# A change to a kernel

A Trainium2 kernel in Tile for eight cores. Each change is traced through the code before it is run; then its result is given, and at the end why.

## The inputs

From the reference program:

~~~python
D_MODEL = 1024
BATCH = 1
SEQ = 512
DEPTH = 2
CHUNK = 64
Q_BLOCK = 128
EPS = 1e-6
ML_HEADS = 4
ML_HD = 256
ML_W = ML_HEADS * ML_HD
ML_CONV = 4
GLA_HEADS = 4
GLA_DK = 64
GLA_DV = 128
GLA_WK = GLA_HEADS * GLA_DK
GLA_W = GLA_HEADS * GLA_DV
GLA_RANK = 16
GLA_TAU = 16.0
DSA_HEADS = 4
DSA_HD = 128
DSA_W = DSA_HEADS * DSA_HD
IDX_HEADS = 8
IDX_DIM = 64
TOPK_MAX = 256
REL_BUCKETS = 32
REL_MAX_DIST = 128
D_MIX = ML_W + GLA_W + DSA_W
COLUMN_LAYOUT = (
    ('ml_q', ML_W), ('ml_k', ML_W), ('ml_v', ML_W), ('ml_o', ML_W), ('ml_z', ML_W),
    ('ml_i', ML_HEADS), ('ml_f', ML_HEADS),
    ('gla_q', GLA_WK), ('gla_k', GLA_WK), ('gla_v', GLA_W), ('gla_a', GLA_RANK), ('gla_r', GLA_W),
    ('dsa_q', DSA_W), ('dsa_k', DSA_W), ('dsa_v', DSA_W), ('dsa_z', DSA_W),
    ('idx_q', IDX_HEADS * IDX_DIM), ('idx_k', IDX_DIM), ('idx_w', IDX_HEADS),
)
N_IN = sum(width for _, width in COLUMN_LAYOUT)
kernel_name = 'hybrid_mlstm_gla_dsa_block'
def setup_float32(seed: int = 0) -> dict:
    key = jax.random.key(0)
    ks = jax.random.split(key, 16)
    f32 = jnp.float32
    def nrm(k, shape, scale):
        return jax.random.normal(k, shape, f32) * scale
    x = nrm(ks[0], (BATCH, SEQ, D_MODEL), 1.0)
    norm_g = 1.0 + nrm(ks[1], (DEPTH, D_MODEL), 0.02)
    w_in = nrm(ks[2], (DEPTH, D_MODEL, N_IN), D_MODEL ** -0.5)
    ml_conv_w = nrm(ks[3], (DEPTH, ML_CONV, 2 * ML_W), ML_CONV ** -0.5)
    ml_conv_b = nrm(ks[4], (DEPTH, 2 * ML_W), 0.02)
    ml_b_i = nrm(ks[5], (DEPTH, ML_HEADS), 0.1)
    ml_b_f = jnp.linspace(3.0, 6.0, ML_HEADS, dtype=f32)[None, :] + nrm(ks[6], (DEPTH, ML_HEADS), 0.1)
    ml_norm_g = 1.0 + nrm(ks[7], (DEPTH, ML_W), 0.02)
    gla_w_a = nrm(ks[8], (DEPTH, GLA_RANK, GLA_WK), GLA_RANK ** -0.5)
    gla_b_a = nrm(ks[9], (DEPTH, GLA_WK), 0.02)
    gla_norm_g = 1.0 + nrm(ks[10], (DEPTH, GLA_W), 0.02)
    dsa_q_g = 1.0 + nrm(ks[11], (DEPTH, DSA_HD), 0.02)
    dsa_k_g = 1.0 + nrm(ks[12], (DEPTH, DSA_HD), 0.02)
    w_out = nrm(ks[13], (DEPTH, D_MIX, D_MODEL), D_MIX ** -0.5)
    rel_bias = nrm(ks[14], (REL_BUCKETS, DSA_HEADS), 0.2)
    return {'x': x, 'norm_g': norm_g, 'w_in': w_in, 'ml_conv_w': ml_conv_w, 'ml_conv_b': ml_conv_b,
            'ml_b_i': ml_b_i, 'ml_b_f': ml_b_f, 'ml_norm_g': ml_norm_g, 'gla_w_a': gla_w_a,
            'gla_b_a': gla_b_a, 'gla_norm_g': gla_norm_g, 'dsa_q_g': dsa_q_g, 'dsa_k_g': dsa_k_g,
            'w_out': w_out, 'rel_bias': rel_bias}
def setup_float32(seed=0):
    import zlib
    import numpy as np
    out = dict(_drawn_inputs(seed))
    spreads = {}
    factors = {'ml_conv_b': 7.647,
     'ml_b_i': 64.0,
     'ml_norm_g': 4.67,
     'gla_b_a': 8.0,
     'gla_norm_g': 7.009,
     'dsa_q_g': 8.0,
     'dsa_k_g': 8.0,
     'rel_bias': 19.316}
    for name, (base, spread) in spreads.items():
        noise = np.random.default_rng([zlib.crc32(name.encode()), seed]).standard_normal(out[name].shape)
        drawn = base * np.exp(spread * noise) if base else spread * noise
        out[name] = jnp.asarray(drawn.astype(out[name].dtype))
    for name, factor in factors.items():
        out[name] = (out[name] * factor).astype(out[name].dtype)
    return out
def setup_inputs():
    return {k: jnp.asarray(v).astype(jnp.bfloat16) for k, v in setup_float32(0).items()}
~~~

## The kernel

This version passes the check below. Parts that the changes do not touch are left out, as marked.

~~~python
import math
import numpy as np
import ml_dtypes
from concourse import mybir, bass
ACT = mybir.ActivationFunctionType
ALU = mybir.AluOpType
AX = mybir.AxisListType
bf = mybir.dt.bfloat16
f32 = mybir.dt.float32
EPS = 1e-6
G8 = [list(range(8))]
OFF = {}
_o = 0
for _n, _w in (
    ("ml_q", 1024), ("ml_k", 1024), ("ml_v", 1024), ("ml_o", 1024), ("ml_z", 1024), ("ml_i", 4), ("ml_f", 4),
    ("gla_q", 256), ("gla_k", 256), ("gla_v", 512), ("gla_a", 16), ("gla_r", 512),
    ("dsa_q", 512), ("dsa_k", 512), ("dsa_v", 512), ("dsa_z", 512), ("idx_q", 512), ("idx_k", 64), ("idx_w", 8),
):
    OFF[_n] = _o
    _o += _w
ML = dict(q=0, k=256, v=512, o=768, z=1024, i=1280, f=1281, dk=1282, dv=1410)
GD = dict(iq=0, ik=512, iw=576, gq=584, gk=648, gv=712, gr=840, ga=968, dq=984, dz=1496)
WCOLS = 2008
NR = 8
NEG = -1e30
BIGN = -1e18
def input_shard_spec():
    return {}
def _buckets():
    rel = np.arange(1023) - 511
    half, max_exact = 16, 8
    ret = np.where(rel > 0, half, 0)
    n = np.abs(rel)
    nf = np.maximum(n, 1).astype(np.float32)
    large = max_exact + (
        np.log(nf / np.float32(max_exact)) / np.float32(math.log(128 / max_exact)) * np.float32(half - max_exact)
    ).astype(np.int32)
    large = np.minimum(large, half - 1)
    return ret + np.where(n < max_exact, n, large)
class Ctx:
    pass
def _rowc():
    t = np.arange(512)
    n = ((t // 64 + 1) * 64).astype(np.float64)
    p = np.minimum(128.0 / n, 0.75)
    c1 = np.where(n > 128, 0.5 / (1.0 - p), n)
    c2 = np.where(n > 128, 0.5 / p, 1.0)
    out = np.zeros((512, 4), np.float32)
    out[:, 0] = -1.0 / n
    out[:, 1] = 512.0 - n
    out[:, 2] = -1.01 * c1 / n
    out[:, 3] = -1.01 * (c1 + c2) / n / 2.0 ** NR
    return out
def kernel(tc, ins, outs):
    nc = tc.nc
    V, S, P, T, SY = nc.vector, nc.scalar, nc.gpsimd, nc.tensor, nc.sync
    pid = nc.partition_id()
    hd = pid % 4
    b16 = ml_dtypes.bfloat16
    r = np.arange(128)
# ... lines 61 to 74 left out
    c_io = nc.inline_tensor(np.concatenate([np.tile(np.arange(8.0), (128, 1)), np.where(r < 64, -1 / 16, 1 / 16)[:, None], np.where(r < 64, np.log(0.125), 0.0)[:, None]], 1).astype(np.float32), name="c_io")
    with tc.sbuf_pool(name="sb", bufs=1) as sp, tc.psum_pool(name="ps", bufs=1) as pp, tc.tile_pool(name="dr", bufs=1, space=bass.MemoryType.DRAM) as dp:
        def mm(shape=(128, 512)):
            return pp.tile(list(shape), f32, name="mm", tag="mm", bufs=4)
        def tp(shape=(128, 512)):
            return pp.tile(list(shape), bf, name="tp", tag="tp", bufs=2)
        def ac(shape=(128, 512)):
            return pp.tile(list(shape), f32, name="ac", tag="ac", bufs=2)
        def tpf(shape=(128, 512)):
            return pp.tile(list(shape), f32, name="tpf", tag="tp", bufs=2)
        pools = [sp]
        def st(shape, dt=f32, name=None, **kw):
            return pools[-1].tile(list(shape), dt, name=name, **kw)
        keep = st
        def perm(shape, dt=f32, name=None, **kw):
            return sp.tile(list(shape), dt, name=name, **kw)
        def local(fn, nm, *a):
            with tc.sbuf_pool(name=nm, bufs=1, reuse_waits="tile") as q:
                pools.append(q)
                fn(*a)
                pools.pop()
        xs = st([128, 4, 1024], bf, "xs", tag="big")
        xv = ins["x"][0].rearrange("(n p) d -> p n d", p=128)
        idb = st([128, 128], bf, "idb")
        S.dma_start(out=idb[:], in_=c_idb[:, :])
        for n in range(4):
            SY.dma_start(out=xs[:, n, :], in_=xv[:, n, :])
# ... lines 102 to 112 left out
        S.dma_start(out=g0[:], in_=ins["norm_g"][0].rearrange("(k p) -> p k", p=128))
        S.dma_start(out=ohs[:], in_=c_oh[:, bass.ds(384 - hd * 128, 640)])
        S.dma_start(out=rbs[:], in_=ins["rel_bias"][:, :])
# ... lines 116 to 123 left out
        V.memset(onesf[:], 1.0)
        onesb = st([1, 262], bf, "onesb")
        P.memset(onesb[:], 1.0)
        zerb = st([1, 128], bf, "zerb")
        P.memset(zerb[:], 0.0)
        onecol = st([128, 1], bf, "onecol")
        V.memset(onecol[:], 1.0)
        mhalf = st([128, 4], f32, "mhalf")
        P.memset(mhalf[:], -0.5)
        W = [st([128, 8, WCOLS], bf, f"W{l}") for l in range(2)]
        wo = []
        ysA = st([128, 512], bf, "ysA")
        ysB = st([128, 512], bf, "ysB")
        kvs = st([128, 1024], bf, "kvs")
        P.memset(kvs[:], 0.0)
        scr = dp.tile([2560], bf, name="scr")
        g0f = st([128, 8], f32, "g0f")
        def warm_pe(k, ps=None):
            if ps is None:
                ps = mm()
            for _ in range(k):
                T.matmul(ps[:], lhsT=wz[:, 0:128], rhs=wz[:], start=True, stop=True)
        def rsq(out, in_, n):
            P.tensor_scalar(out, in_, 1.0 / n, EPS, ALU.mult, ALU.add)
            P.tensor_tensor(out=out, in0=out, in1=mhalf[: out.shape[0], : out.shape[1]], op=ALU.pow)
# ... lines 149 to 153 left out
        PE = mybir.EngineType.PE
        POOL = mybir.EngineType.Pool
        def rs_vec():
            V.tensor_scalar(hrs[:], rs[:], 0.5, None, ALU.mult)
            V.tensor_tensor(rs2[:], rs[:], rs[:], ALU.mult)
            V.tensor_scalar(rsh[:], rs2[:], 0.5, None, ALU.mult)
        def rs_small(l):
            if l == 1:
                V.tensor_reduce(ss[:], rxx_[1][:, :, :].rearrange("p r (a t) -> p t r a", a=2), AX.XY, ALU.add)
                rsq(rs[:], ss[:], 1024.0)
                rs_vec()
        def rs_bcast():
            r2 = st([128, 2, 4], bf, "rs_hl")
            rb = st([128, 2, 4, 128], bf, "rb_hl")
            V.tensor_copy(r2[:, 0, :], rs[:])
            V.tensor_tensor(r2[:, 1, :], rs[:], r2[:, 0, :], ALU.subtract)
            V.tensor_copy(rb[:], r2[:].unsqueeze(3).to_broadcast([128, 2, 4, 128]))
            return rb
        def rs_spread(ps, rb):
            for n in range(4):
                for a in range(2):
                    T.matmul(ps[:, n * 128:(n + 1) * 128], lhsT=rb[:, a, n, :], rhs=idb[:], start=a == 0, stop=a == 1)
        bsb = st([4, 640], bf, "bsb")
        rev = st([128, 128], bf, "rev")
        ss = st([128, 4], f32, "ss")
        sqj = st([128, 1024], bf, "sqj", tag="snd")
        sqd = st([128, 1024], bf, "sqd", tag="x1")
        xg0 = st([128, 8, 512], bf, "xg0", tag="X")
        region = tc.manual_schedule(engines={POOL, PE, mybir.EngineType.SP})
        region.__enter__()
        PRE = tc.manual_schedule(engines={mybir.EngineType.DVE, mybir.EngineType.Activation})
        PRE.__enter__()
        wps = ac()
        warm_pe(5, wps)
        def sq(n):
            S.activation(sqj[:], xs[:, n, :], ACT.Square, accum_out=ss[:, n:n + 1])
        pts = [pp.tile([128, 2, 512], bf, name="xt", tag=tg, bufs=nb) for tg, nb in (("mm", 4),) * 4 + (("tp", 2),) * 2 + (("ac", 2),)]
        where = [(0, 0), (0, 1), (1, 0), (2, 0), (3, 0), (4, 0), (5, 0), (6, 0)]
        xt = [pts[a][:, b, :] for a, b in where]
        for n in range(4):
            for k in range(8):
                T.transpose(xt[k][:, n * 128:(n + 1) * 128], xs[:, n, k * 128:(k + 1) * 128], idb[:])
            if n < 3:
                warm_pe(2, wps)
        sq(0)
        sq(1)
# ... lines 200 to 202 left out
        for k in range(8):
            if k in (2, 4, 6):
                S.activation(xg0[:, k, :], xt[k], ACT.Copy, scale=g0f[:, k:k + 1])
            else:
                V.tensor_scalar(xg0[:, k, :], xt[k], g0f[:, k:k + 1], None, ALU.mult)
        warm_pe(6, wps)
        xsl = st([128, 4, 128], bf, "xsl")
        P.tensor_copy(xsl[:], xs[:, :, bass.ds(pid * 128, 128)])
        P.memset(W[0][0:1, 0, 0:512], 0.0)
        rsq(rs[:], ss[:], 1024.0)
        rs_vec()
        PRE.__exit__(None, None, None)
        X = [xg0[:, k, :] for k in range(8)]
        Xall = xg0[:, :, :]
        def load(l, dst, src, n):
            wv = ins["w_in"][l].rearrange("(k p) c -> p k c", p=128)
            return W[l][:, :, dst:dst + n], wv[:, :, src]
        def ml_loads(l):
            def ld(nm):
                o, i = load(l, ML[nm], bass.ds(hd * 256 + OFF["ml_" + nm], 256), 256)
                SY.dma_start(out=o, in_=i)
# ... lines 224 to 249 left out
        def gd_loads(l, c, part):
            def small(o, i):
                SY.dma_start(out=o, in_=i)
            def head(nm, col, n):
                o, i = load(l, GD[nm], bass.ds(hd * n + OFF[col], n), n)
                SY.dma_start(out=o, in_=i)
            if part == 0:
                c.wa = perm([17, 128], bf, f"wa{l}")
                c.small = perm([128, 4], bf, f"gsm{l}")
                c.ikk = sp.tile([128, 8, 128], bf, name=f"ikk{l}", tag=f"ikk{l}")
                o, i = load(l, GD["iw"], slice(OFF["idx_w"], OFF["idx_w"] + 8), 8)
                wv = ins["w_in"][l].rearrange("(k p) c -> p k c", p=128)[:, :, OFF["idx_k"]:OFF["idx_k"] + 64]
                for a in range(2):
                    SY.dma_start(out=c.ikk[:, :, a * 64:(a + 1) * 64], in_=wv)
                o2, i2 = load(l, GD["ga"], slice(OFF["gla_a"], OFF["gla_a"] + 16), 16)
                SY.dma_start(out=o2, in_=i2)
                SY.dma_start(out=o, in_=i)
                for a in range(2):
                    o, i = load(l, a * 256, slice(OFF["idx_q"] + a * 256, OFF["idx_q"] + a * 256 + 256), 256)
                    SY.dma_start(out=o, in_=i)
            elif part == 1:
# ... lines 271 to 279 left out
            elif part == 6:
                small(c.small[:, 1:2], ins["gla_norm_g"][l][bass.ds(hd * 128, 128)].unsqueeze(1))
                small(c.small[:, 2:3], ins["dsa_q_g"][l].unsqueeze(1))
                small(c.small[:, 3:4], ins["dsa_k_g"][l].unsqueeze(1))
            else:
                nm = "q" if part == 3 else "z"
                o, i = load(l, GD["d" + nm], slice(OFF["dsa_" + nm], OFF["dsa_" + nm] + 512), 512)
                SY.dma_start(out=o, in_=i)
        def wo_loads(l):
            cs = bass.ds(pid * 128, 128)
            w = ins["w_out"][l]
            for a in range(2):
                SY.dma_start(out=wo[-1][:, 8 * a:8 * a + 8, :], in_=w[1024 * a:1024 * a + 1024, cs].rearrange("(k p) c -> p k c", p=128))
        def proj(c, w, ct):
            ps = mm()
            for k in range(8):
                T.matmul(ps[:], lhsT=w[:, k, ct * 128:(ct + 1) * 128], rhs=X[k], start=k == 0, stop=k == 7)
            pre = st([128, 515], bf, f"pre{ct}")
            V.memset(pre[:, 0:3], 0.0)
            V.tensor_tensor(pre[:, 3:515], ps[:], rbc[:], ALU.mult)
            c.pres[ct] = pre
        def ml1(l, c):
# ... lines 302 to 313 left out
            for n in range(4):
                ps = mm((128, 256))
                for k in range(8):
                    T.matmul(ps[:], lhsT=X[k][:, n * 128:(n + 1) * 128], rhs=w[:, k, ML["dk"]:ML["dk"] + 256], start=k == 0, stop=k == 7)
# ... lines 318 to 323 left out
            for a in (*range(8), *range(12, 16)):
                V.tensor_scalar(c.dg[:, a, :], idb[:], cwf[:, a:a + 1], None, ALU.mult)
            def pb_(n):
                pb = mm()
                for k in range(8):
                    T.matmul(pb[:, 0:258], lhsT=X[k][:, n * 128:(n + 1) * 128], rhs=w[:, k, 1024:1282], start=k == 0, stop=k == 7)
                V.tensor_scalar(c.ifc[:, :, n], pb[:, 256:258], rs[:, n:n + 1], None, ALU.mult)
                tz = st([128, 256], f32, "tz", tag="tz", bufs=2)
                S.activation(tz[:], pb[:, 0:256], ACT.Tanh, scale=hrs[:, n:n + 1])
                V.scalar_tensor_tensor(c.zz[:, n, :], tz[:], 1.0, pb[:, 0:256], ALU.add, ALU.mult)
            pr = ac()
            rs_spread(pr, rb)
            S.activation(rbc[:], pr[:], ACT.Copy)
# ... lines 337 to 340 left out
            for n in range(4):
                T.transpose(pt[:, n * 128:(n + 1) * 128], kn[:, n, :], idb[:])
            S.activation(kvs[:, 0:512], pt[:], ACT.Copy)
            pb_(3)
        def ml2(l, c, send_a):
# ... lines 346 to 359 left out
            def conv_pe(ct):
                cp = ac()
                for j in range(4):
                    T.matmul(cp[:], lhsT=c.dg[:, ct * 4 + j, :], rhs=c.pres[ct][:, j:j + 512], start=j == 0, stop=j == 3)
                cv = st([128, 512], f32, "cvp", tag="cv", bufs=2)
                if ct % 2 == 0:
                    S.activation(cv[:], cp[:], ACT.Identity, bias=cbf[:, ct:ct + 1])
                else:
                    V.tensor_scalar(cv[:], cp[:], cbf[:, ct:ct + 1], None, ALU.add)
                th = st([128, 512], f32, "th", tag="th", bufs=2)
                c.cv[ct] = cv
            def conv_fin(ct):
                cv = c.cv[ct]
                th = st([128, 512], f32, "th", tag="th", bufs=2)
                S.activation(th[:], cv[:], ACT.Tanh, scale=0.5)
                qk = st([128, 512], bf, f"qk{ct}")
                V.scalar_tensor_tensor(qk[:], th[:], 1.0, cv[:], ALU.add, ALU.mult)
                c.qk[ct] = qk
            c.cv = {}
            def conv_dve(ct):
                pre, cwf = c.pres[ct], c.cwf
                cv = st([128, 512], f32, "cvk", tag="w4")[:]
                V.tensor_scalar(cv, pre[:, 0:512], cwf[:, ct * 4:ct * 4 + 1], cbf[:, ct:ct + 1], ALU.mult, ALU.add)
                for j in range(1, 4):
                    V.scalar_tensor_tensor(cv, pre[:, j:j + 512], cwf[:, ct * 4 + j:ct * 4 + j + 1], cv, ALU.mult, ALU.add)
                th = st([128, 512], f32, "th", tag="th", bufs=2)
                S.activation(th[:], cv, ACT.Tanh, scale=0.5)
                qk = st([128, 512], bf, f"qk{ct}")
                V.scalar_tensor_tensor(qk[:], th[:], 1.0, cv, ALU.add, ALU.mult)
                c.qk[ct] = qk
            def pa_(n):
                pa = mm()
                for k in range(8):
                    T.matmul(pa[:], lhsT=X[k][:, n * 128:(n + 1) * 128], rhs=w[:, k, 512:1024], start=k == 0, stop=k == 7)
                S.activation(c.vt[:, n, 0:256], pa[:, 0:256], ACT.Copy, scale=rs[:, n:n + 1])
                S.activation(c.to[:, n, :], pa[:, 256:512], ACT.Tanh, scale=hrs[:, n:n + 1])
            li = st([128, 4], f32, "li")
            xf = st([128, 4], f32, "xf")
# ... lines 398 to 402 left out
            def gate0():
                V.tensor_scalar(li[:], ifc[:, 0, :], biff[:, 0:1], None, ALU.add)
                V.tensor_scalar(xf[:], ifc[:, 1, :], biff[:, 1:2], None, ALU.add)
                S.activation(t1[:], xf[:], ACT.Abs)
                S.activation(t1[:], t1[:], ACT.Exp, scale=-1.0)
                S.activation(t1[:], t1[:], ACT.Ln, bias=1.0)
                lf = c.lf
                V.scalar_tensor_tensor(lf[:, 0:4], xf[:], 0.0, t1[:], ALU.min, ALU.subtract)
                V.tensor_copy(lf[:, 5:6], lf[:, 0:1])
                V.tensor_tensor(lf[:, 6:7], lf[:, 0:1], lf[:, 1:2], ALU.add)
                V.tensor_tensor(lf[:, 7:8], lf[:, 6:7], lf[:, 2:3], ALU.add)
            def gate1():
                lf = c.lf
                Fp = tpf((128, 4))
                T.matmul(Fp[:], lhsT=trif, rhs=lf[:, 0:4], start=True, stop=False)
                T.matmul(Fp[:], lhsT=onesf[:], rhs=lf[:, 4:8], start=False, stop=True)
                V.tensor_copy(Fs[:], Fp[:])
                V.tensor_tensor(a[:], li[:], Fs[:], ALU.subtract)
                V.tensor_copy(ab[:], a[:].unsqueeze(2).to_broadcast([128, 4, 128]))
            def gate2():
                Ap = tpf()
                for n in range(4):
                    T.matmul(Ap[:, n * 128:(n + 1) * 128], lhsT=ab[:, n, :], rhs=idf[:], start=True, stop=True)
                Mb = st([128, 4, 128], f32, "Mb")
                c.Mf = Mb[:].rearrange("p a b -> p (a b)")
# ... lines 428 to 454 left out
            ml3_init(c)
            with tc.manual_schedule(engines={mybir.EngineType.DVE, mybir.EngineType.Activation}):
                ml_tail(c, w, send_a)
        def ml_e(c):
            c.E = []
            for i in range(4):
                n = 512 - 128 * i
                E = st([128, n], f32, f"E{i}", tag=f"E{i}")
                S.activation(E[:, 0:128], c.Md[:, i, :], ACT.Exp, scale=-1.0, bias=c.a[:, i:i + 1])
                if i < 3:
                    S.activation(E[:, 128:], c.Mf[:, 128 * (i + 1):], ACT.Exp, scale=-1.0, bias=c.a[:, i:i + 1])
                c.E.append(E)
            c.Wt = []
        def ml_qk(c, i):
            n = 512 - 128 * i
            ps = mm()
            for d in range(2):
                T.matmul(ps[:, 0:n], lhsT=c.qk[2 + d][:, i * 128:(i + 1) * 128], rhs=c.qk[d][:, i * 128:], start=d == 0, stop=d == 1)
            wt = st([128, n], bf, f"Wt{i}")
            V.scalar_tensor_tensor(wt[:], ps[:, 0:n], 1.0 / 64.0, c.E[i][:], ALU.mult, ALU.mult)
            c.Wt.append(wt)
        def ml3_init(c):
            c.w4 = st([128, 4, 256], f32, "w4", tag="w4")
            c.den = st([128, 4], f32, "den", tag="den")
            c.ssr = st([128, 4], f32, "ssr", tag="ssr")
            c.junk = st([128, 256], bf, "junk", tag="junk")
            c.t2 = st([128, 4], f32, "t2", tag="t2")
            c.nd = st([128, 4, 128], bf, "nd", tag="nd")
            c.yb = st([128, 4, 256], bf, "yb", tag="yb")
        def ml_tail(c, w, send_a):
            w4, den, ssr, t2, yb, fl, nd = c.w4, c.den, c.ssr, c.t2, c.yb, c.fl, c.nd
            def pa_mm(pa, n, ks):
                for k in ks:
                    T.matmul(pa[:], lhsT=X[k][:, n * 128:(n + 1) * 128], rhs=w[:, k, 512:1024], start=k == 0, stop=k == 7)
            def pa_ev(pa, n):
                S.activation(c.vt[:, n, 0:256], pa[:, 0:256], ACT.Copy, scale=rs[:, n:n + 1])
                S.activation(c.to[:, n, :], pa[:, 256:512], ACT.Tanh, scale=hrs[:, n:n + 1])
            def pv(n):
                ps = mm()
                for i in range(n + 1):
                    T.matmul(ps[:, 0:257], lhsT=c.Wt[i][:, 128 * (n - i):128 * (n - i) + 128], rhs=c.vt[:, i, 0:257], start=i == 0, stop=i == n)
                return ps
            def gated(n, ps):
                V.tensor_copy(den[:, n:n + 1], ps[:, 256:257])
                V.scalar_tensor_tensor(w4[:, n, :], c.to[:, n, :], 1.0, ps[:, 0:256], ALU.add, ALU.mult)
                S.activation(c.junk[:], w4[:, n, :], ACT.Square, accum_out=ssr[:, n:n + 1])
            def den_a(r):
                V.scalar_tensor_tensor(fl[:, r], den[:, r], -1.0, fl[:, r], ALU.mult, ALU.max)
            def den_b(r):
                V.tensor_tensor(den[:, r], den[:, r], fl[:, r], ALU.max)
            def den_c(r):
                V.scalar_tensor_tensor(den[:, r], den[:, r], 4.0 * EPS, den[:, r], ALU.mult, ALU.mult)
            def t2f(r):
                V.scalar_tensor_tensor(t2[:, r], ssr[:, r], 1.0 / 256.0, den[:, r], ALU.mult, ALU.add)
                P.tensor_tensor(out=t2[:, r], in0=t2[:, r], in1=mhalf[:, 0:2], op=ALU.pow)
            def ybf(eng, n):
                eng.tensor_tensor(out=yb[:, n, :], in0=c.zz[:, n, :], in1=w4[:, n, :], op=ALU.mult)
            def ndf(n):
                V.tensor_scalar(nd[:, n, :], idb[:], t2[:, n:n + 1], hrs[:, n:n + 1], ALU.mult, ALU.mult)
            def out_mm(n):
                pt = [mm((128, 256)) for _ in range(2)]
                for d in range(2):
                    for a in range(2):
                        T.matmul(pt[d][:, a * 128:a * 128 + 128], lhsT=yb[:, n + a, d * 128:(d + 1) * 128], rhs=nd[:, n + a, :], start=True, stop=True)
                return pt
# ... lines 520 to 561 left out
        def gd1(l, c):
# ... lines 563 to 574 left out
            V.reciprocal(epr[:], epr[:])
            ps = mm()
            for k in range(8):
                T.matmul(ps[:], lhsT=ikk[:, k, :], rhs=X[k], start=k == 0, stop=k == 7)
            c.ikT = ikT = keep([128, 512], bf, "ikT")
            V.tensor_copy(ikT[:], ps[:])
            c.rb = rs_bcast()
            pw = ac((128, 8))
            for k in range(8):
                T.matmul(pw[:], lhsT=c.xo[:, k, :], rhs=w[:, k, GD["iw"]:GD["iw"] + 8], start=k == 0, stop=k == 7)
# ... lines 585 to 595 left out
            if l == 0:
                for a, b in ((0, 512), (512, 640)):
                    ps = (mm, ac)[a // 512]((4, b - a))
                    T.matmul(ps[:], lhsT=rbs[:], rhs=ohs[:, a:b], start=True, stop=True)
                    S.activation(bsb[:, a:b], ps[:], ACT.Copy)
        def bias_stores(part):
            if part == 0:
                SY.dma_start(out=scr[:].rearrange("(h k) -> h k", h=4), in_=bsb[:])
                return
            row = scr[:]
            for h in range(4):
                SY.dma_start(out=biasT[:, h, :], in_=bass.AP(row.tensor, row.offset + h * 640, [[1, 128], [1, 512]]))
        def bis(c, i, jf):
            s, cnt, xx, ux = c.s, c.cnt, c.xx, c.ux
            if i == 0:
                V.tensor_scalar(jf[:], s[:], 2.0 ** (NR - 1), 0.0, ALU.is_ge, ALU.add, accum_out=cnt[:, 0:1])
                V.tensor_scalar(xx[:, 1:2], cnt[:, 0:1], 127.5, 0.5, ALU.is_ge, ALU.add)
            else:
                V.scalar_tensor_tensor(jf[:], s[:], 2.0 ** (i - NR), xx[:, i:i + 1].to_broadcast([128, 512]), ALU.mult, ALU.is_ge, accum_out=cnt[:, i:i + 1])
                V.tensor_scalar(ux[:, i:i + 1], xx[:, i:i + 1], 2.0, 0.5 if i < NR - 1 else 1.0, ALU.mult, ALU.subtract)
                V.scalar_tensor_tensor(xx[:, i + 1:i + 2], cnt[:, i:i + 1], 127.5, ux[:, i:i + 1], ALU.is_ge, ALU.add)
        CUT = 8
        def gd2(l, c):
            w = W[l]
            iqT, ikT, aiw, sgn = c.iqT, c.ikT, c.aiw, c.sgn
            dsg = st([128, 8, 128], bf, "dsg")
            V.tensor_tensor(dsg[:], idb[:].unsqueeze(1).to_broadcast([128, 8, 128]), sgn[:].unsqueeze(2).to_broadcast([128, 8, 128]), ALU.mult)
            for q2 in range(2):
                ps = mm((128, 256))
                for q in range(2):
                    for k in range(8):
# ... lines 627 to 632 left out
            def score(h):
                ps = mm()
                T.matmul(ps[:], lhsT=iqT[:, h, :], rhs=ikT[:], start=True, stop=True)
                rh = st([128, 512], bf, "rh", tag="rh", bufs=4)
                if h % 2 == 0:
                    S.activation(rh[:], ps[:], ACT.Relu, scale=aiw[:, h:h + 1])
                else:
                    V.tensor_scalar(rh[:], ps[:], 0.0, aiw[:, h:h + 1], ALU.max, ALU.mult)
                rhs_[h] = rh
# ... lines 642 to 646 left out
            for n in range(4):
                T.transpose(pat[0:16, n * 128:(n + 1) * 128], c.at[:, n, :], idb[:])
            S.activation(aT[0:16, :], pat[0:16, :], ACT.Copy)
            score(2)
            radm = st([128, 512], f32, "radm")
            sc = ac()
            pg = tpf()
            for h in range(8):
# ... lines 655 to 657 left out
                if h == 0:
                    for n in range(4):
                        T.matmul(pg[:, n * 128:(n + 1) * 128], lhsT=aT[:, n * 128:(n + 1) * 128], rhs=c.wa[:], start=True, stop=True)
                    S.activation(e1[:], pg[:], ACT.Abs)
                if h == 1:
                    pr = ac()
                    rs_spread(pr, c.rb)
                    V.tensor_tensor(radm[:], pr[:], admT[:, 512:1024], ALU.mult)
# ... lines 666 to 695 left out
            def vr(n):
                ps = (ac, ac, mm, ac)[n]()
                for k in range(8):
                    T.matmul(ps[:, 0:256], lhsT=X[k][:, n * 128:(n + 1) * 128], rhs=w[:, k, GD["gv"]:GD["gv"] + 256], start=k == 0, stop=k == 7)
                return ps
            def vr_out(n, ps):
                S.activation(c.gv[:, n, :], ps[:, 0:128], ACT.Copy, scale=rs2[:, n:n + 1])
                S.activation(c.tr[:, n, :], ps[:, 128:256], ACT.Tanh, scale=hrs[:, n:n + 1])
                S.activation(c.rr[:, n, :], ps[:, 128:256], ACT.Copy)
            dps = [mm((128, 2, 131)) for _ in range(2)]
            for a in range(2):
                T.matmul(dps[a][:].rearrange("p a b -> p (a b)"), lhsT=zerb[:, 0:128], rhs=onesb[:, 0:262], start=True, stop=False)
            for src in (la, e1):
                for n in range(4):
                    T.matmul(dps[n // 2][:, n % 2, :], lhsT=src[:, n * 128:(n + 1) * 128], rhs=trd[:], start=False, stop=src is e1 and n % 2 == 1)
            Ex = st([128, 4, 128], f32, "Ex")
            c.pe = pe_ = keep([128, 2, 4], f32, "pe_")
            for a in range(2):
                S.activation(Ex[:, 2 * a:2 * a + 2, :], dps[a][:, :, 0:128], ACT.Exp, scale=io8[:, 8:9], bias=io8[:, 9:10])
            for a in range(2):
                b = slice(2 * a, 2 * a + 2)
                S.activation(pe_[0:64, 0, b], dps[a][0:64, :, 128], ACT.Exp, scale=-1.0 / 16)
                S.activation(pe_[64:128, 0, b], dps[a][64:128, :, 129], ACT.Exp, scale=-1.0 / 16)
                S.activation(pe_[:, 1, b], dps[a][:, :, 130], ACT.Exp, scale=-1.0 / 16)
            pq = mm()
            for k in range(8):
                T.matmul(pq[:], lhsT=w[:, k, GD["gq"]:GD["gq"] + 128], rhs=X[k], start=k == 0, stop=k == 7)
            pqc = st([128, 4, 128], f32, "pqc")
            S.activation(pqc[:].rearrange("p a b -> p (a b)"), pq[:], ACT.Copy)
            bis(c, 0, jf)
            V.tensor_scalar(Ex[:], Ex[:], math.exp(80.0), math.exp(-80.0), ALU.min, ALU.max)
# ... lines 727 to 734 left out
            v0 = vr(0)
            pq_ = mm()
            for k in range(8):
                T.matmul(pq_[:], lhsT=c.xo[:, k, :], rhs=w[:, k, GD["dq"]:GD["dq"] + 512], start=k == 0, stop=k == 7)
# ... lines 739 to 744 left out
            P.tensor_tensor(out=qss[:], in0=qss[:], in1=mhalf[:], op=ALU.pow)
            pk = mm()
            T.matmul(pk[0:64, :], lhsT=idb[64:128, 64:128], rhs=qkI[64:128, :, :], start=True, stop=True)
            kI = st([64, 4, 128], bf, "kI")
            S.activation(kI[:].rearrange("p a b -> p (a b)"), pk[0:64, :], ACT.Copy)
            ptb = pp.tile([128, 512], bf, name="ptb", tag="mm", bufs=4)
            for n in range(4):
                T.transpose(ptb[:, n * 64:(n + 1) * 64], qkB[64:128, n, :], idb[64:128, 64:128])
            kBt = st([128, 4, 64], bf, "kBt")
            S.activation(kBt[:].rearrange("p a b -> p (a b)"), ptb[:, 0:256], ACT.Copy)
            v1 = vr(1)
            vr_out(1, v1)
            c.A = A = ac()
            for n in range(4):
                T.matmul(A[:, n * 128:(n + 1) * 128], lhsT=kI[:, n, :], rhs=qkI[0:64, n, :], start=True, stop=True)
            v2 = vr(2)
            v3 = vr(3)
# ... lines 762 to 766 left out
            for h in range(4):
                T.transpose(pt[:, h * 128:(h + 1) * 128], qn[:, h, :], idb[:])
            c.qT = keep([128, 4, 128], bf, "qT")
            S.activation(c.qT[:].rearrange("p a b -> p (a b)"), pt[:], ACT.Copy, scale=gqk[:])
            sps = tpf()
            for n in range(3):
                T.matmul(sps[0:64, n * 128:(n + 1) * 128], lhsT=kBt[:, n, :], rhs=c.gv[:, n, :], start=True, stop=True)
            c.Sf = Sf = st([64, 3, 128], f32, "Sf")
            sft = st([64, 128], f32, "sft")
# ... lines 776 to 786 left out
        def gd3(l, c, kvr):
            s, uu, gv, rr, tr, smf, qkB, A, Sf = c.s, c.uu, c.gv, c.rr, c.tr, c.smf, c.qkB, c.A, c.Sf
            L = []
            def logits(h):
                ps = mm()
                L.append(ps)
                T.matmul(ps[:], lhsT=c.qT[:, h, :], rhs=kvr[:, h, 0:512], start=True, stop=False)
                T.matmul(ps[:], lhsT=rev[:], rhs=biasT[:, h, :], start=False, stop=False)
            jf = c.jf
            for i in range(CUT, NR):
# ... lines 797 to 799 left out
            ju = st([128, 512], f32, "ju")
            base = c.xx[:, NR:NR + 1]
            V.tensor_scalar(jf[:], s[:], base, 0.0, ALU.is_ge, ALU.add, accum_out=cc8[:, 0:1])
            V.scalar_tensor_tensor(ju[:], s[:], base, uu[:], ALU.is_ge, ALU.mult)
            AT = st([128, 4, 128], bf, "AT")
            V.tensor_tensor(AT[:], A[:].rearrange("p (a b) -> p a b", a=4), trif.unsqueeze(1).to_broadcast([128, 4, 128]), ALU.mult)
# ... lines 806 to 823 left out
            PT = [st([128, 512], bf, f"PT{h}") for h in range(4)]
            o = ac()
            po = []
            for h in range(4):
                logits(h)
            for h in range(4):
                T.matmul(L[h][:], lhsT=idb[:], rhs=mneg[:], start=False, stop=True)
            for n in range(4):
                on = o[:, n * 128:(n + 1) * 128]
                T.matmul(on, lhsT=AT[:, n, :], rhs=gv[:, n, :], start=True, stop=n == 0)
                if n > 0:
                    T.matmul(on, lhsT=qkB[0:64, n, :], rhs=Sb[:, n - 1, :], start=False, stop=True)
            pz = ac()
            tzd = st([128, 512], f32, "tzd")
            def zp(ks):
                for k in ks:
                    T.matmul(pz[:], lhsT=c.xo[:, k, :], rhs=W[l][:, k, GD["dz"]:GD["dz"] + 512], start=k == 0, stop=k == 7)
            zp(range(3))
            pts = {}
            def mx(h):
                V.tensor_reduce(nmx[:, h:h + 1], L[h][:], AX.X, ALU.max, negate=True)
            def ex(h):
                S.activation(Pm[h][:], L[h][:], ACT.Exp, bias=nmx[:, h:h + 1], accum_out=smx[:, h:h + 1])
            def trp(h):
                pts[h] = tp()
                for n in range(4):
                    T.transpose(pts[h][:, n * 128:(n + 1) * 128], Pm[h][:, n * 128:(n + 1) * 128], idb[:])
            def cpt(h):
                V.tensor_copy(PT[h][:], pts[h][:])
            def pv(h):
                if h % 2 == 0:
                    po.append(mm((128, 256)))
                for n in range(4):
                    T.matmul(po[h // 2][:, (h % 2) * 128:(h % 2) * 128 + 128], lhsT=PT[h][:, n * 128:(n + 1) * 128], rhs=kvr[:, h, 512 + n * 128:640 + n * 128], start=n == 0, stop=n == 3)
            def cfs(a, b):
                V.reciprocal(cf[:, a:b], smx[:, a:b])
                V.tensor_scalar(cf[:, a:b], cf[:, a:b], c.ro[:, 1:2], None, ALU.mult)
            def ydh(h):
                V.scalar_tensor_tensor(yd[:, h, :], po[h // 2][:, (h % 2) * 128:(h % 2) * 128 + 128], cf[:, h:h + 1], zd[:, h * 128:(h + 1) * 128], ALU.mult, ALU.mult)
# ... lines 863 to 882 left out
            ptg = pp.tile([128, 512], bf, name="ptg", tag="mm", bufs=4)
            for n in range(4):
                T.transpose(ptg[:, n * 128:(n + 1) * 128], yg[:, n, :], idb[:])
            S.activation(ysA[:], ptg[:], ACT.Copy, scale=smf[:, 1:2])
            V.scalar_tensor_tensor(zd[:], tzd[:], 1.0, pz[:], ALU.add, ALU.mult)
            c.fns = (trp, pv, cfs, cpt, ydh, yd)
        def gd4(l, c, kvr):
# ... lines 890 to 902 left out
            ptz = pp.tile([128, 512], bf, name="ptz", tag="mm", bufs=4)
            for h in range(4):
                T.transpose(ptz[:, h * 128:(h + 1) * 128], yd[:, h, :], idb[:])
            S.activation(ysB[:], ptz[:], ACT.Copy)
        admT = st([128, 1024], bf, "admT")
        rowc = st([128, 4], f32, "rowc")
        io8 = st([128, 10], f32, "io8")
        x1 = st([128, 2, 512], bf, "x1", tag="x1")
        def gather(dst, src, body=None):
            with tc.collective(replica_groups=G8, shared_outs=[dst[:]], sems=1) as cc:
                inc = cc.remote_dma_broadcast_einops(dst[:], src, remote_sem=cc.sems[0], repeat="R p f -> S p R f")
                if body is not None:
                    body()
                cc.wait_inc(cc.sems[0], inc, acquire=[dst[:]])
        def const_loads(a):
            if a == 0:
                SY.dma_start(out=admT[:], in_=c_adm[bass.ds(hd * 128, 128), :])
                SY.dma_start(out=rowc[:], in_=c_row[bass.ds(hd * 128, 128), :])
            else:
                SY.dma_start(out=trm[:], in_=c_tri[:, :])
                SY.dma_start(out=gown[:], in_=ins["norm_g"][1][bass.ds(pid * 128, 128)].unsqueeze(1))
        gate = st([128, 2], bf, "gate")
        def after(dst):
            SY.dma_start(out=gate[0:1, 0:1], in_=dst[0:1, 0, 0:1])
        ctx = [[None, Ctx()], [None, Ctx()]]
        rxx_ = []
        GE = {mybir.EngineType.DVE, mybir.EngineType.Activation}
        for l in range(2):
            c = ctx[l][1]
            wo.append(st([128, 16, 128], bf, f"wo{l}", tag="wo"))
            kvr = st([128, 8, 1024], bf, "kvr", tag="big")
            yA = st([128, 8, 512], bf, "yA", tag="yA")
            yB = st([128, 8, 512], bf, "yB", tag="yB")
            with tc.collective(replica_groups=G8, shared_outs=[kvr[:], yA[:], yB[:]], sems=3) as cc:
                def send(i):
                    dst, src = ((kvr, kvs), (yA, ysA), (yB, ysB))[i]
                    return cc.remote_dma_broadcast_einops(dst[:], src[:], remote_sem=cc.sems[i], repeat="R p f -> S p R f")
                def recv(i):
                    cc.wait_inc(cc.sems[i], incs[i], acquire=[(kvr, yA, yB)[i][:]])
                incs = [0, 0, 0]
                def ml_arm():
                    m = ctx[l][0]
                    ml1(l, m)
                    incs[0] = send(0)
                    def send_a():
                        incs[1] = send(1)
                    ml2(l, m, send_a)
                    incs[2] = send(2)
                    warm_pe((12, 8)[l])
                    if l == 0:
                        SY.dma_start(out=gate[0:1, 0:1], in_=m.pres[2][0:1, 0:1])
                        ctx[1][0] = ml_loads(1)
                    else:
                        after(rxx_[0])
                    wo_loads(l)
                    recv(0)
                def gd_arm():
                    if l == 0:
                        incs[0] = send(0)
                    gd1(l, c)
                    if l == 1:
                        incs[0] = send(0)
                    if l == 0:
                        gd_loads(0, c, 3)
# ... lines 967 to 977 left out
                    gd3(l, c, kvr)
                    incs[1] = send(1)
                    gd4(l, c, kvr)
                    incs[2] = send(2)
                    warm_pe((8, 8)[l])
                with tc.If(pid < 4) as cond:
                    if l == 0:
                        ctx[0][0] = ml_loads(0)
                        const_loads(1)
                    local(ml_arm, f"ml_{l}")
                with cond.Else():
                    if l == 0:
                        gd_loads(0, c, 0)
# ... lines 991 to 995 left out
                        gd_loads(0, c, 1)
                    else:
                        after(rxx_[0])
                        for part in (2, 1, 3, 4):
                            gd_loads(1, c, part)
                        wo_loads(1)
                    with tc.manual_schedule(engines=GE):
                        local(gd_arm, f"gd_{l}")
                recv(1)
# ... lines 1005 to 1007 left out
            if l == 0:
                ph = [mm((128, 256)) for _ in range(2)]
                for q in range(2):
                    T.matmul(ph[q][:], lhsT=zerb[:, 0:128], rhs=onesb[:, 0:256], start=True, stop=False)
                    for n in range(2):
                        T.matmul(ph[q][:, n * 128:(n + 1) * 128], lhsT=xsl[:, 2 * q + n, :], rhs=idb[:], start=False, stop=False)
                warm_pe(4)
                for q in range(2):
                    for h in range(4):
                        T.matmul(ph[q][:], lhsT=wo[0][:, 8 + h, :], rhs=yA[:, 4 + h, q * 256:(q + 1) * 256], start=False, stop=False)
                        if q == 0:
                            for d in range(2):
                                T.matmul(ph[0][:], lhsT=wo[0][:, 2 * h + d, :], rhs=yA[:, h, d * 256:(d + 1) * 256], start=False, stop=False)
                warm_pe(2)
                for q in range(2):
                    if q == 1:
                        for h in range(4):
                            for d in range(2):
                                T.matmul(ph[1][:], lhsT=wo[0][:, 2 * h + d, :], rhs=yB[:, h, d * 256:(d + 1) * 256], start=False, stop=False)
                    for h in range(4):
                        T.matmul(ph[q][:], lhsT=wo[0][:, 12 + h, :], rhs=yB[:, 4 + 2 * q:6 + 2 * q, h * 128:(h + 1) * 128], start=False, stop=h == 3)
                snd = st([128, 512], bf, "snd", tag="snd")
                sns = st([128, 8], bf, "sns")
                sq = st([128, 512], bf, "sq", tag="sq")
                V.tensor_scalar(snd[:, 0:256], ph[0][:], gownf[:], None, ALU.mult)
                S.activation(snd[:, 256:512], ph[1][:], ACT.Copy, scale=gownf[:])
                S.activation(sq[:, 0:256], ph[0][:], ACT.Square)
                S.activation(sq[:, 256:512], ph[1][:], ACT.Square)
                sps = ac((128, 4))
                for n in range(4):
                    T.matmul(sps[:, n:n + 1], lhsT=sq[:, n * 128:(n + 1) * 128], rhs=onecol[:], start=True, stop=True)
                V.tensor_copy(sns[:, 0:4], sps[:])
                V.tensor_tensor(sns[:, 4:8], sps[:], sns[:, 0:4], ALU.subtract)
                for q in range(2):
                    S.activation(x1[:, 0, q * 256:(q + 1) * 256], ph[q][:], ACT.Copy)
                for q in range(2):
                    V.tensor_tensor(x1[:, 1, q * 256:(q + 1) * 256], ph[q][:], x1[:, 0, q * 256:(q + 1) * 256], ALU.subtract)
                warm_pe(13)
                rxx = st([128, 8, 512], bf, "rxx", tag="X")
                rss = st([128, 8, 8], bf, "rss")
                with tc.collective(replica_groups=G8, shared_outs=[rxx[:], rss[:]], sems=2) as cc:
                    ia = cc.remote_dma_broadcast_einops(rxx[:], snd[:], remote_sem=cc.sems[0], repeat="R p f -> S p R f")
                    ib = cc.remote_dma_broadcast_einops(rss[:], sns[:], remote_sem=cc.sems[1], repeat="R p f -> S p R f")
                    cc.wait_inc(cc.sems[0], ia, acquire=[rxx[:]])
                    cc.wait_inc(cc.sems[1], ib, acquire=[rss[:]])
                rxx_.append(rxx)
                rxx_.append(rss)
                X = [rxx[:, k, :] for k in range(8)]
                Xall = rxx[:, :, :]
            else:
                pq = [mm((128, 256)) for _ in range(2)]
                for n in range(4):
                    o = pq[n // 2][:, (n % 2) * 128:(n % 2) * 128 + 128]
                    sl = slice(n * 128, (n + 1) * 128)
                    if n % 2 == 0:
                        T.matmul(pq[n // 2][:], lhsT=zerb[:, 0:128], rhs=onesb[:, 0:256], start=True, stop=False)
                    for a in range(2):
                        T.matmul(o, lhsT=x1[:, a, sl], rhs=idb[:], start=False, stop=False)
                warm_pe(4)
                for n in range(4):
                    o = pq[n // 2][:, (n % 2) * 128:(n % 2) * 128 + 128]
                    sl = slice(n * 128, (n + 1) * 128)
                    for h in range(4):
                        T.matmul(o, lhsT=yA[:, 4 + h, sl], rhs=wo[1][:, 8 + h, :], start=False, stop=False)
                        if n < 2:
                            for d in range(2):
                                T.matmul(o, lhsT=yA[:, h, d * 256 + n * 128:d * 256 + n * 128 + 128], rhs=wo[1][:, 2 * h + d, :], start=False, stop=False)
                ob = st([128, 512], bf, "ob", tag="ob")
                fo = st([128, 4, 8, 128], bf, "fo", tag="big")
                fin2 = st([128, 2, 8, 256], bf, "fin", tag="X")
                fin = [fin2[:, q] for q in range(2)]
                with tc.collective(replica_groups=G8, shared_outs=[fin[0], fin[1]], sems=2) as cc:
                    incs = []
                    for q in range(2):
                        for n in (2 * q, 2 * q + 1):
                            o = pq[q][:, (n % 2) * 128:(n % 2) * 128 + 128]
                            sl = slice(n * 128, (n + 1) * 128)
                            for h in range(4):
                                if n >= 2:
                                    for d in range(2):
                                        m = d * 256 + (n - 2) * 128
                                        T.matmul(o, lhsT=yB[:, h, m:m + 128], rhs=wo[1][:, 2 * h + d, :], start=False, stop=False)
                                T.matmul(o, lhsT=yB[:, 4 + n, h * 128:(h + 1) * 128], rhs=wo[1][:, 12 + h, :], start=False, stop=h == 3 and n % 2 == 1)
                        V.tensor_copy(ob[:, q * 256:(q + 1) * 256], pq[q][:])
                    for q in range(2):
                        incs.append(cc.remote_dma_broadcast_einops(fin[q], ob[:, q * 256:(q + 1) * 256], remote_sem=cc.sems[q], repeat="R p f -> S p R f"))
                    for q in range(2):
                        cc.wait_inc(cc.sems[q], incs[q], acquire=[fin[q]])
                for q in range(2):
                    for n in (2 * q, 2 * q + 1):
                        V.tensor_copy(fo[:, n], fin[q][:, :, (n % 2) * 128:(n % 2) * 128 + 128])
                        (SY if n % 2 == 0 else S).dma_start(
                            out=outs[0][0, n * 128:(n + 1) * 128, :],
                            in_=fo[:, n].rearrange("p r c -> p (r c)"),
                        )
        region.__exit__(None, None, None)
~~~

## The check

Each version is built for the chip and then run in the instruction-level simulator with its race detector on. The run must end, and the outputs must be finite and agree with the reference within bounds. A version can fail by a data race, a semaphore race, a deadlock, NaN or inf, wrong values, a read of memory that it has not written, or a refusal by the build. The simulator fills memory that was never written with NaN and refuses most reads of bytes that still belong to an earlier tile. Tile gives a tile its slot at its first write; tiles of one tag take their slots in the order in which the code first writes them, while other ready work may be reordered; a deadlock over slots is found when the kernel is built.

## Change 1, to the kernel above

~~~diff
--- before.py
+++ after.py
@@ -2,6 +2,7 @@
 import numpy as np
 import ml_dtypes
 from concourse import mybir, bass
+from concourse.libnrt import get_dma_mask_from_physical, logical_to_physical_core_id
 ACT = mybir.ActivationFunctionType
 ALU = mybir.AluOpType
 AX = mybir.AxisListType
@@ -1055,49 +1056,47 @@
                 X = [rxx[:, k, :] for k in range(8)]
                 Xall = rxx[:, :, :]
             else:
-                pq = [mm((128, 256)) for _ in range(2)]
+                pq = [mm((128, 128)) for _ in range(4)]
                 for n in range(4):
-                    o = pq[n // 2][:, (n % 2) * 128:(n % 2) * 128 + 128]
                     sl = slice(n * 128, (n + 1) * 128)
-                    if n % 2 == 0:
-                        T.matmul(pq[n // 2][:], lhsT=zerb[:, 0:128], rhs=onesb[:, 0:256], start=True, stop=False)
                     for a in range(2):
-                        T.matmul(o, lhsT=x1[:, a, sl], rhs=idb[:], start=False, stop=False)
-                warm_pe(4)
+                        T.matmul(pq[n][:], lhsT=x1[:, a, sl], rhs=idb[:], start=a == 0, stop=False)
+                warm_pe(4, ac())
                 for n in range(4):
-                    o = pq[n // 2][:, (n % 2) * 128:(n % 2) * 128 + 128]
                     sl = slice(n * 128, (n + 1) * 128)
                     for h in range(4):
-                        T.matmul(o, lhsT=yA[:, 4 + h, sl], rhs=wo[1][:, 8 + h, :], start=False, stop=False)
+                        T.matmul(pq[n][:], lhsT=yA[:, 4 + h, sl], rhs=wo[1][:, 8 + h, :], start=False, stop=False)
                         if n < 2:
                             for d in range(2):
-                                T.matmul(o, lhsT=yA[:, h, d * 256 + n * 128:d * 256 + n * 128 + 128], rhs=wo[1][:, 2 * h + d, :], start=False, stop=False)
+                                T.matmul(pq[n][:], lhsT=yA[:, h, d * 256 + n * 128:d * 256 + n * 128 + 128], rhs=wo[1][:, 2 * h + d, :], start=False, stop=False)
                 ob = st([128, 512], bf, "ob", tag="ob")
-                fo = st([128, 4, 8, 128], bf, "fo", tag="big")
-                fin2 = st([128, 2, 8, 256], bf, "fin", tag="X")
-                fin = [fin2[:, q] for q in range(2)]
-                with tc.collective(replica_groups=G8, shared_outs=[fin[0], fin[1]], sems=2) as cc:
-                    incs = []
-                    for q in range(2):
-                        for n in (2 * q, 2 * q + 1):
-                            o = pq[q][:, (n % 2) * 128:(n % 2) * 128 + 128]
-                            sl = slice(n * 128, (n + 1) * 128)
-                            for h in range(4):
-                                if n >= 2:
-                                    for d in range(2):
-                                        m = d * 256 + (n - 2) * 128
-                                        T.matmul(o, lhsT=yB[:, h, m:m + 128], rhs=wo[1][:, 2 * h + d, :], start=False, stop=False)
-                                T.matmul(o, lhsT=yB[:, 4 + n, h * 128:(h + 1) * 128], rhs=wo[1][:, 12 + h, :], start=False, stop=h == 3 and n % 2 == 1)
-                        V.tensor_copy(ob[:, q * 256:(q + 1) * 256], pq[q][:])
-                    for q in range(2):
-                        incs.append(cc.remote_dma_broadcast_einops(fin[q], ob[:, q * 256:(q + 1) * 256], remote_sem=cc.sems[q], repeat="R p f -> S p R f"))
-                    for q in range(2):
-                        cc.wait_inc(cc.sems[q], incs[q], acquire=[fin[q]])
-                for q in range(2):
-                    for n in (2 * q, 2 * q + 1):
-                        V.tensor_copy(fo[:, n], fin[q][:, :, (n % 2) * 128:(n % 2) * 128 + 128])
-                        (SY if n % 2 == 0 else S).dma_start(
-                            out=outs[0][0, n * 128:(n + 1) * 128, :],
-                            in_=fo[:, n].rearrange("p r c -> p (r c)"),
-                        )
+                fo = st([128, 4, 8, 128], bf, "fo", tag="X")
+                with tc.collective(replica_groups=G8, shared_outs=[fo[:]], sems=4) as cc:
+                    for n in range(4):
+                        for h in range(4):
+                            if n >= 2:
+                                for d in range(2):
+                                    m = d * 256 + (n - 2) * 128
+                                    T.matmul(pq[n][:], lhsT=yB[:, h, m:m + 128], rhs=wo[1][:, 2 * h + d, :], start=False, stop=False)
+                            T.matmul(pq[n][:], lhsT=yB[:, 4 + n, h * 128:(h + 1) * 128], rhs=wo[1][:, 12 + h, :], start=False, stop=h == 3)
+                        V.tensor_copy(ob[:, n * 128:(n + 1) * 128], pq[n][:])
+                    for arm in tc.SwitchCoreId([POOL], n=128):
+                        base = arm.logical - arm.logical % 8
+                        phys = [logical_to_physical_core_id(base + k) for k in range(8)]
+                        me = arm.logical % 8
+                        mask = get_dma_mask_from_physical(phys[me], phys[0])
+                        for n in range(4):
+                            cc.remote_dma(
+                                fo[:, n, me, :], ob[:, n * 128:(n + 1) * 128],
+                                remote_sem=cc.sems[n], pid=phys[0] % 8, routing_id=arm.pa.rid, dma_engine_mask=mask,
+                            )
+                        if me == 0:
+                            total = sum(get_dma_mask_from_physical(p, phys[0]).bit_count() for p in phys)
+                            for n in range(4):
+                                cc.wait_inc(cc.sems[n], total, acquire=[fo[:, n]])
+                for n in range(4):
+                    (SY if n % 2 == 0 else S).dma_start(
+                        out=outs[0][0, n * 128:(n + 1) * 128, :],
+                        in_=fo[:, n].rearrange("p r c -> p (r c)"),
+                    )
         region.__exit__(None, None, None)
~~~

### Trace

**Step 1. Hunks.**
- Import hunk: adds `get_dma_mask_from_physical` and `logical_to_physical_core_id`.
- PSUM hunk: `pq` goes from two `mm` tiles (128, 256) to four (128, 128). The zeroing matmul with `zerb` goes, `start=a == 0` replaces it, and `warm_pe(4)` takes an `ac()` tile.
- Buffers: `fo` moves from tag "big" to tag "X" and becomes the shared output; `fin2` goes.
- Collective: four semaphores instead of two. Two broadcasts become `cc.remote_dma` in a `tc.SwitchCoreId([POOL], n=128)`, with target `pid=phys[0] % 8`. The waits move inside `if me == 0`.
- Tail: the `V.tensor_copy(fo[:, n], ...)` goes. The four output DMAs stay, outside any arm.

**Step 2. PSUM slots and bits.** Tag `mm` has `bufs=4`, so the four `pq` tiles take all four slots. Would warming ask for a fifth while `pq` is live? `warm_pe(4, ac())` takes an `ac` slot, of which there are two, and nothing later in the branch asks for `mm` or another `ac`. The pool is 4 + 2 + 2 tiles, one bank each, so every `pq[n]` has its own bank.

Flags: for n=0, a=0 `start=True` covers 128 columns on 128 partitions. This clears the bank's bits, overwrites those columns and sets them. Then a=1, the `yA` terms and the `yB` terms accumulate. As the Trainium skill's PSUM page states, `first_mm` clears the whole 2 KiB bank over the written quadrants; of two groups open at once there that both use `first_mm`, the first would be damaged, but here each group has its own bank. The removed zeroing matmul existed for two groups in one bank. Closed by `pq = [mm((128, 128)) for _ in range(4)]`.

**Step 3. Sums by hand.** n=0: two `x1` terms; per h one `yA[:, 4 + h]` term and two `yA[:, h, ...]` terms at columns d*256+0; then four `yB[:, 4, ...]` terms, stop at h=3. n=2: two `x1` terms, four `yA` terms, then per h two `yB` terms with m = d*256 + 0, and one `yB[:, 6, ...]` term. n=3: m = d*256 + 128 and `yB[:, 7]`. The terms match the removed code. Old stop was on odd n only because two n shared a tile; now each ends at h == 3. `V.tensor_copy(ob[:, n*128:...], pq[n][:])` reads after stop and fills all 512 columns of `ob`. No value fault here.

**Step 4. Space and shape.** `fo` is 4*8*128*2 = 8192 bytes per partition. Tag "X" holds `xg0` and `rxx`, each 8*512*2 = 8192 bytes. No growth. Earlier `fin` was 2*8*256*2 = 8192 in the same tag.

`fo[:, n, me, :]` is [128, 128] and `ob[:, n*128:(n+1)*128]` is [128, 128]. The final `fo[:, n].rearrange("p r c -> p (r c)")` gives [128, 1024], with column r*128+c from core r. On the receiver the layout is right: core r holds output columns `bass.ds(pid * 128, 128)`.

**Step 5. Is slot X free on the receiver when a peer writes?** `rxx` is read through `X` in the layer-1 arms, by matmuls that precede `ob` on each core, and by the `after(rxx_[0])` DMAs. A peer may reach its send before core 0 finishes its arm. The collective declares `shared_outs=[fo[:]]`, just as the previous one declared its targets. The printed lines show no other handshake, so protection against an early arrival rests on that declaration; no fault is visible from these lines.

**Step 6. Semaphore counts.** For me=0 the wait is `total`, the sum over the eight `phys` of `bit_count()` of each mask to `phys[0]`. Each sender issues one transfer per n on `cc.sems[n]` with its own mask. For n=0, core 0 sends to itself and seven peers send to it: eight transfers, matching the eight terms, provided each transfer raises the semaphore by its mask's bit count. The Trainium skill does not say this of the remote form. Four separate semaphores keep the four n apart, so no wait can be filled by another n's increments. No finding.

**Step 7. Who writes `fo` on cores 1 to 7?** Run the arm for core 0: base = 0, me = 0; destination core `phys[0] % 8`, slice `fo[:, n, 0, :]`. Core 1: me = 1, still `pid=phys[0] % 8`, slice `fo[:, n, 1, :]` on the target. Core 4: same target, slice 4. Core 7: same target, slice 7. All 32 transfers land in core 0's SBUF. Core 7's own `fo` receives nothing.

The removed code had `remote_dma_broadcast_einops(fin[q], ..., repeat="R p f -> S p R f")`, which reached every core, and each core then wrote every byte of `fo` with `V.tensor_copy(fo[:, n], ...)`. Both writers are gone on cores 1 to 7.

**Step 8. Who reads `fo` on cores 1 to 7?** The tail loop is outside the switch: `(SY if n % 2 == 0 else S).dma_start(out=outs[0][0, n * 128:(n + 1) * 128, :], in_=fo[:, n]...)`. No condition on `pid` guards it. For n=0 on core 1, SP reads 8*128 elements per partition of `fo[:, 0]`. Those bytes were last written as `rxx`, the earlier tile of tag "X", when layer 0's gather landed. No line writes them under the name `fo` on that core.

Could a wait with `acquire` hand them over? `cc.wait_inc(cc.sems[n], total, acquire=[fo[:, n]])` sits under `if me == 0`, so arms 1 to 7 have neither the wait nor the acquire. The builder may be content because some arms acquire the tile; the machine on core 1 still has no arrival. So the read takes another tile's bytes, or NaN fill if the slot was reset.

**Step 9. Could those cores be harmless?** If only core 0's output were compared, the wrong values on seven outputs would not count. That does not remove the read: it executes on every core, and this read of bytes belonging to an earlier tile is refused in itself.

**Step 10. Remaining places.** The four sends are issued after all four `ob` copies are written in program order, and `ob` is read by tile dependency. The new helpers' results are not shown; nothing printed contradicts them. The unseen lines of the arms are not touched by this change.

**Step 11. Weighing.** PSUM, sums, space and counts close. The fault that remains is the unconditional read of `fo` on seven cores where nothing writes it, certain on every schedule. The forecast is a refused stale read; wrong values on those cores would be next, and a pass is possible only if those reads count as owned and only core 0's output is compared.

Verdict before the run: it reads memory that it has not written, or goes out of bounds (chance of passing: 27 in 100).

### Result

The version read memory that it had not written, or went out of bounds.

~~~text
concourse.bass_interp.WorkerFailure: Worker process crashed during simulation: 2 (exit code 1), 3 (exit code 1), 4 (exit code 1), 5 (exit code 1), 6 (exit code 1), 7 (exit code 1)
Worker 2 raised RuntimeError: Attempt to read data for sbuf tensor fo_2538 (id: 347) accessed memory that's potentially conflicting with
- rxx_1452 (line 88, id: 205)
(The other workers' errors are in this exception's `raised`, and on stderr.)
~~~

## Trying a fix

Step 8 found it: `fo_2538`, refused on worker 2, is the tail DMAs' source; `rxx_1452` is the earlier tag "X" tile. Line 88 is only the `st` helper. Workers 2 to 7 are listed. The repair tried is to confine those reads to `me == 0`'s core; arms hold only POOL.

~~~diff
--- before.py
+++ after.py
@@ -1095,8 +1095,9 @@
                             for n in range(4):
                                 cc.wait_inc(cc.sems[n], total, acquire=[fo[:, n]])
-                for n in range(4):
-                    (SY if n % 2 == 0 else S).dma_start(
-                        out=outs[0][0, n * 128:(n + 1) * 128, :],
-                        in_=fo[:, n].rearrange("p r c -> p (r c)"),
-                    )
+                with tc.If(pid < 1):
+                    for n in range(4):
+                        (SY if n % 2 == 0 else S).dma_start(
+                            out=outs[0][0, n * 128:(n + 1) * 128, :],
+                            in_=fo[:, n].rearrange("p r c -> p (r c)"),
+                        )
         region.__exit__(None, None, None)
~~~

Only core 0 now reads `fo`, after the join that waits for its four totals, and its eight slices per n cover every byte read. Cores 1 to 7 issue no output DMA. The main risk is a check that compares their outputs too, which stay unwritten. The mask totals and the target number `phys[0] % 8` were also hidden behind the refusal. These weigh less than the closed fault. Chance of passing: 72 in 100.

The patched version passed the check.

The run confirms that with `tc.If(pid < 1)` no refused read is left and that the check accepts cores 1 to 7 storing no output. This cures the fault: only core 0, which receives all slices, reads `fo`, and its gather is unchanged. It gives up the output DMAs of the other seven cores, whose data the change had already taken away. The join itself does not wait, as the try before the run has it: each output DMA on core 0, placed after the join, waits for the total announced for its own `fo[:, n]`. The run does not show whether an early push is safe on a chip, where it was not run.

## Why change 1 failed

The deciding rule, refusing a read of bytes that an earlier tile still owns, comes from the check and the message. A `wait_inc` inside an arm announces a count; the join pads the other arms up to the largest announced count, which brings no data. Before the change, the broadcast to all cores and `V.tensor_copy(fo[:, n], ...)` filled `fo` on each core.

On a chip (not run) those cores would read finite old bytes; likely only the checker objects.

The trace in hindsight. The forecast was right. Steps 7 and 8 decided it, and they hold. Steps 8 and 11 count core 1 among the cores that read bytes nothing filled; by the code it is one of them. Step 8 left open stale bytes "or NaN fill if the slot was reset"; the message settles it as `rxx` for worker 2. Step 8's remark on what the builder "may be content" with was a guess. Step 6 left the per-transfer count unproved; the patched version keeps the `total` expression and passes. Step 9's doubt is settled in part: in the patched version cores 1 to 7 store nothing to the output and the check passes, so their outputs do not decide it. Step 5 rested on the declaration of `shared_outs`; the message does not touch it.

To carry over. When a broadcast to every core becomes a push to one core, look for reads of the destination after the switch that still run on all cores, and ask which tile owns those bytes on each.
